# A change to a kernel

A Trainium2 kernel in Tile. Each change is traced through the code before it is run; then its result is given, and at the end why.

## The inputs

From the reference program:

~~~python
D_MODEL = 1024
BATCH = 1
SEQ = 2048
DEPTH = 1
HEAD_DIM = 64
HEADS_PER_GROUP = 8
DILATION_GROUPS = ((128, 1), (512, 4), (2048, 16))
N_GROUPS = len(DILATION_GROUPS)
ATTN_QKV_WIDTH = N_GROUPS * HEADS_PER_GROUP * HEAD_DIM
ATTN_OUT_WIDTH = HEADS_PER_GROUP * HEAD_DIM
BAND_BLOCK = 128
ROPE_THETA = 10000.0
LRU_WIDTH = 1024
LRU_BLOCKS = 16
LRU_BLOCK_WIDTH = LRU_WIDTH // LRU_BLOCKS
CONV_WIDTH = 4
LRU_C = 8.0
N_BRANCHES = 2
SPLIT_SIZES = (ATTN_QKV_WIDTH, ATTN_QKV_WIDTH, ATTN_QKV_WIDTH, ATTN_OUT_WIDTH,
               LRU_WIDTH, LRU_WIDTH, N_BRANCHES * D_MODEL)
IN_WIDTH = sum(SPLIT_SIZES)
SPLIT_POINTS = [int(v) for v in np.cumsum(SPLIT_SIZES)[:-1]]
DEEPNORM_ALPHA = (2.0 * DEPTH) ** 0.25
DEEPNORM_BETA = (8.0 * DEPTH) ** -0.25
LN_EPS = 1e-5
NEG_INF = -1e30
kernel_name = "hybrid_dilated_attn_rglru_deepnorm"
~~~

The reference program's inputs, by name, type and shape:

~~~text
x: float32 [1, 2048, 1024]
w_in: float32 [1, 1024, 9216]
b_in: float32 [1, 9216]
conv_w: float32 [1, 4, 1024]
conv_b: float32 [1, 1024]
lru_wr: float32 [1, 16, 64, 64]
lru_br: float32 [1, 1024]
lru_wi: float32 [1, 16, 64, 64]
lru_bi: float32 [1, 1024]
lru_lambda: float32 [1, 1024]
w_attn_proj: float32 [1, 512, 1024]
w_lru_proj: float32 [1, 1024, 1024]
w_out: float32 [1, 1024, 1024]
b_out: float32 [1, 1024]
ln_gain: float32 [1, 1024]
ln_bias: float32 [1, 1024]
~~~

## The kernel

This version passes the check below. Parts that the changes do not touch are left out, as marked.

~~~python
from contextlib import ExitStack
import concourse.bass as bass
import concourse.tile as tile
from concourse import mybir
from concourse.masks import make_identity
from concourse._compat import with_exitstack
F32 = mybir.dt.float32
F32R = mybir.dt.float32r
AF = mybir.ActivationFunctionType
ALU = mybir.AluOpType
PSUM = bass.MemoryType.PSUM
DRAM = bass.MemoryType.DRAM
P = 128
S = 2048
D = 1024
KT = 8
NCH = 4
CH = 512
HP = 4
NEG = 1e30
ALPHA = 2.0 ** 0.25
EPS = 1e-5
FT_Q, FT_K, FT_V = 0, 12, 24
FT_GA, FT_U, FT_GL, FT_MA, FT_MB = 36, 40, 48, 56, 64
@with_exitstack
def hybrid_block_kernel(ctx: ExitStack, tc: tile.TileContext, a: dict, out: bass.AP):
    nc = tc.nc
    sp, act, dve, pool, pe = nc.sync, nc.scalar, nc.vector, nc.gpsimd, nc.tensor
    def flat(t):
        return t.bitcast(F32)
    dram = ctx.enter_context(tc.tile_pool(name="dram", bufs=1, space=DRAM))
    ga_scr = dram.tile([4 * P, S], F32, name="ga_scr")
    o_scr = [[dram.tile([S, 132], F32, name=f"o_scr{g}{hp}") for hp in range(HP)] for g in range(3)]
    at_scr = dram.tile([4 * P, S], F32, name="at_scr")
    hb_scr = dram.tile([D, S], F32, name="hb_scr")
    mg_scr = dram.tile([2 * D, S], F32, name="mg_scr")
    yb_scr = dram.tile([D, S], F32, name="yb_scr")
    v_scr = [[dram.tile([S, 260], F32, name=f"v_scr{g}{j}") for j in range(2)] for g in range(3)]
    qk_scr = {(n, u): dram.tile([P, S], F32, name=f"{n}_scr{u}") for u in range(12) for n in ("qh", "ql", "k")}
    wl_scr = [dram.tile([P, 7, CH], F32, name=f"wl_scr{p}") for p in range(36)]
    u_scr = [dram.tile([P, CH], F32, name=f"u_scr{i}") for i in range(8)]
    cst = ctx.enter_context(tc.tile_pool(name="cst", bufs=1))
    ident = cst.tile([P, P], F32, name="ident")
    make_identity(nc, ident)
    mask = cst.tile([P, 256], F32, name="mask")
# ... lines 46 to 50 left out
    b72 = cst.tile([P, 72], F32, name="b72")
    pool.dma_start(b72[:, FT_V:], a["b_in"][:, FT_V:])
    pool.dma_start(b72[:, 0:FT_V], a["b_in"].rearrange("(h d) f -> d h f", h=2)[:, :, 0:FT_V])
    bh = cst.tile([P, 72], F32, name="bh")
    bn = cst.tile([P, 72], F32, name="bn")
    lr = cst.tile([P, 8, 8], F32, name="lr")
    pool.dma_start(lr, a["lru_vec"])
    brh = cst.tile([P, 2, 8], F32, name="brh")
    sp2 = cst.tile([P, 8], F32, name="sp2")
    def softplus():
        lam = lr[:, 7, :]
        t = [cst.tile([P, 8], F32, name=f"spt{i}") for i in range(4)]
# ... lines 63 to 76 left out
    X = ctx.enter_context(tc.tile_pool(name="X", bufs=1))
    def big(slot, shape, dt, name):
        return (Y if slot[0] == "Y" else Z if slot[0] == "Z" else X).tile(shape, dt, name=name, tag=slot)
    now = {"n": 0}
    late, pe_late = [], []
    def later(lag, fn):
        late.append((now["n"] + lag, fn))
    def pe_later(lag, fn):
        pe_late.append((now["n"] + lag, fn))
    def run(queue):
        due = [x for x in queue if x[0] <= now["n"]]
        queue[:] = [x for x in queue if x[0] > now["n"]]
        for _, fn in due:
            fn()
    E = mybir.EngineType
    ctx.enter_context(tc.manual_schedule(engines={E.PE, E.Activation, E.DVE, E.Pool, E.SP}))
    UNIT = {1: "A11", 2: "A12", 3: "S4", 4: "A22", 5: "S1", 6: "S2", 7: "S3"}
    BLK = {1: "B11", 2: "B21", 3: "B22", 4: "T4", 5: "T1", 6: "T2", 7: "T3"}
    XSLOT = {"B11": "X2", "B21": "X3", "T2": "X4", "T3": "X5", "T1": "X1", "T4": "X0", "B12": "X0", "B22": "XA"}
    PLAIN = [(fi, k, c) for c in range(2) for k in range(2) for fi in range(2)]
    MID, EDGE = (1, 6, 7, 5, 2, 4, 3), (1, 2, 6, 7, 4, 5, 3)
    stA = ctx.enter_context(ExitStack())
    sl_p = stA.enter_context(tc.tile_pool(name="sl_p", bufs=1))
    ps = stA.enter_context(tc.tile_pool(name="ps", bufs=2, space=PSUM))
    NS, NL = 32, 4
    TRACE = False
    vacant = list(range(NS))
    home = {}
    def take(name, dt=F32R):
        if not vacant:
            raise RuntimeError(f"no slot at {now['n']}: {[x[1].name if hasattr(x[1],'name') else x[1] for x in home.values()]} chains {len(chains)}")
        i = vacant.pop(0)
        t = sl_p.tile([P, CH], dt, tag=f"s{i}", name=name)
        home[id(t)] = (i, t)
        return t
    def give(*ts):
        for t in ts:
            vacant.append(home.pop(id(t))[0])
    def give_sent(*ts):
        for t in ts:
            later(2, lambda t=t: give(t))
    lo_vacant = list(range(NL))
    def take_lo(name):
        i = lo_vacant.pop(0)
        return i, sl_p.tile([P, 2, CH], F32R, tag=f"lo{i}", name=name)
    half_t = cst.tile([P, 1], F32, name="half_t")
    dve.memset(half_t, 0.5)
    one_t = cst.tile([P, 1], F32, name="one_t")
    dve.memset(one_t, 1.0)
    LEN = 2.75
    chains = []
    left = {}
    class Ask:
        def __init__(self, lag=1, need=0, keep=3, cond=None, **eng):
            self.lag, self.need, self.cond, self.eng = lag, need and need + keep, cond, eng
    def spend(**eng):
        for k, v in eng.items():
            left[k] = left.get(k, 0.0) - v
    def start_chain(gen, rank=0):
        chains.append([now["n"], next(gen), gen, now["n"] + rank])
        chains.sort(key=lambda ch: ch[3])
    def run_chains():
        for ch in list(chains):
            while True:
                t, ask, gen, rank = ch
                if now["n"] < t + ask.lag or len(vacant) < ask.need:
                    break
                if ask.cond and not ask.cond():
                    break
                if any(left[e] <= 0 for e in ask.eng):
                    break
                spend(**ask.eng)
                try:
                    ch[:] = [now["n"], next(gen), gen, rank]
                except StopIteration:
                    chains.remove(ch)
                    break
    XB = {}
    xr = {}
    def new_block(n):
        XB[n] = big(XSLOT[n], [P, 4, 2, CH], F32R, f"x{n}") if XSLOT[n] != "XA" else \
            sl_p.tile([P, 4, 2, CH], F32R, tag="XA", name=f"x{n}")
    def hi_lo(n, kk, src, eng=dve):
        t = XB[n][:, kk]
        act.activation(t[:, 0], src, AF.Copy)
        eng.tensor_tensor(out=t[:, 1], in0=src, in1=flat(t[:, 0]), op=ALU.subtract)
    def load_raw(b, c, kk, eng=sp):
        kx = kk + (4 if b[1] == "2" else 0)
        r = xr[b, kk] = take(f"x{b}{c}{kk}", F32)
        eng.dma_start(r, a["xT"][:, kx, c * CH:(c + 1) * CH])
    def drop_raw(b, kk):
        give(xr.pop((b, kk)))
    def tt(eng, out, in0, in1, op):
        eng.tensor_tensor(out=out, in0=in0, in1=in1, op=op)
    U, LO, raw = {}, {}, {}
    def load_w(s, n, eng=sp):
        r = raw[s, n] = take(f"w{n}_{s}", F32)
        eng.dma_start(r.rearrange("p (k f) -> p k f", f=P), w_part(s, "A21" if n[0] == "S" else n))
    def w_part(s, n):
        f = plan[s][1][int(n[1]) - 1][0]
        k = 4 * (int(n[2]) - 1)
        return a["w_in"][f, :, k:k + 4, :]
    def added(s, n, x):
        t = raw[s, n].rearrange("p (k f) -> p k f", f=P)
        pool.dma_start(t, w_part(s, x), accum_op=ALU.add)
    def sums(s):
        def add(n, x, y):
            t = raw[s, n] = take(f"{n}_{s}", F32)
            tt(dve, t, raw[s, x], raw[s, y], ALU.add)
        if plan[s][0]:
            add("S1", "S3", "A22")
        add("S2", "S1", "A11")
        add("S4", "S2", "A12")
        if plan[s][0]:
            tt(dve, raw[s, "S3"], raw[s, "S3"], raw[s, "A11"], ALU.add)
            spend(DVE=2.6)
        else:
            spend(DVE=1.8)
    def by_head(t, mixed=True):
        return t.rearrange("p (k d h) -> p k h d" if mixed else "p (k h d) -> p k h d", h=2, d=64)
    def prep_w(s, j):
        n = units_of(s)[j]
        r = raw.pop((s, n))
        h = take(f"h{n}_{s}")
        heads = by_head if plan[s][4] == "qk" else (lambda t, mixed=True: t)
        act.activation(heads(h), heads(r, False), AF.Copy)
        spend(ACT=.66)
        if (s, j // 2) not in LO:
            LO[s, j // 2] = take_lo(f"l{j}_{s}")
        l = LO[s, j // 2][1][:, j % 2]
        if plan[s][2] is None or not plan[s][0]:
            eng = pool if j % 2 == 0 and plan[s][2] else dve
            tt(eng, heads(l), heads(r, False), heads(flat(h)), ALU.subtract)
            if eng is pool:
                spend(POOL=1.55)
            else:
                spend(DVE=.93)
        give(r)
        U[s, n] = (h, l)
        if plan[s][2] and not plan[s][0] and (j % 2 or j == 6):
            jj = j - j % 2
            t = LO[s, j // 2][1][:, 0:j - jj + 1]
            later(2, lambda: sp.dma_start(wl_scr[plan[s][3]][:, jj:j + 1], flat(t)))
    def load_lo(s, j):
        t = LO[s, j // 2] = take_lo(f"l{j}_{s}")
        n = 1 if j == 6 else 2
        sp.dma_start(flat(t[1][:, 0:n]), wl_scr[plan[s][3]][:, j:j + n])
    def units_of(s):
        return ("A11", "A21", "A12", "A22") if plan[s][2] is None else [UNIT[p] for p in plan[s][2]]
    lo_, up_ = slice(0, 64), slice(64, P)
    CS = {}
    def blocks(t, g):
        return t.rearrange("p (r j) -> p j r", r=4 if g == 1 else 16)
# ... lines 230 to 258 left out
        hi = take("hi" + nm)
        act.activation(hi, flat(rp), AF.Copy, scale=0.125)
        dve.scalar_tensor_tensor(out=rp, in0=flat(rp), scalar=0.125, in1=flat(hi), op0=ALU.mult, op1=ALU.subtract)
        yield Ask()
        for t, part in ((hi, "qh"), (rp, "ql")):
# ... lines 264 to 270 left out
    vs_free = [sl_p.tile([P, 4, 130], F32, name=f"vs{j}") for j in range(2)]
# ... lines 272 to 275 left out
    def v_chain(vt, sgn, f, c):
        g, hp = divmod(f - FT_V, 4)
        st = {}
        def turn():
            tp = st["tp"] = ps.tile([P, 4, P], F32, tag="t", name=f"vtp{f}_{c}", bufs=2)
            for b in range(4):
                pe.transpose(tp[:, b, :], flat(vt)[:, b * P:(b + 1) * P], ident)
            give(vt)
# ... lines 284 to 294 left out
    def store_chain(t, dst):
        yield Ask()
        sp.dma_start(dst, t)
        give_sent(t)
    def mg_chain(y, sgn, f, c, bank=None):
        i = f - FT_MA
        if bank is None:
            yield Ask(lag=0, ACT=.66)
        act.activation(y, y if bank is None else bank, AF.Tanh, scale=0.5 * sgn, bias=bh[:, f:f + 1])
        if now["n"] >= base[NQ - 1]:
            act.dma_start(mg_scr[i * P:(i + 1) * P, c * CH:(c + 1) * CH], y)
            give(y)
            return
        yield Ask()
        sp.dma_start(mg_scr[i * P:(i + 1) * P, c * CH:(c + 1) * CH], y)
        give_sent(y)
# ... lines 311 to 313 left out
        act.activation(t, y, AF.Tanh, scale=0.5 * sgn, bias=bh[:, f:f + 1])
        act.activation(y, y, AF.Identity, scale=0.5 * sgn, bias=bh[:, f:f + 1])
# ... lines 316 to 332 left out
    lrn = cst.tile([P, 4, 8], F32, name="lrn")
    ubs = sl_p.tile([P, 8, 5, 5], F32, name="ubs")
    hst = sl_p.tile([P, 8, 2], F32, name="hst")
    dve.memset(ubs, 0.0)
    dve.memset(hst, 0.0)
    ub_free = [sl_p.tile([P, CH + 4], F32, name=f"ub{j}") for j in range(3)]
    GLG, GW = {}, {}
# ... lines 340 to 342 left out
    def lru(i, c, ub):
# ... lines 344 to 383 left out
        def gates():
            for j in range(2):
                g = ps.tile([P, CH], F32, tag="g", name=f"g{j}{nm}", bufs=2)
                pe.matmul(g, gw[:, 0, j], vh, start=True, stop=False)
                pe.matmul(g, gw[:, 0, j], vl, start=False, stop=False)
                pe.matmul(g, gw[:, 1, j], vh, start=False, stop=True)
                pg.append(g)
            give(vh, vl)
            if c in ((0, 3) if i in put_off else (1, 3)):
                give(GW[i])
# ... lines 394 to 400 left out
        act.activation(e, tr, AF.Exp, scale=sp2n[:, i:i + 1], bias=sp2n[:, i:i + 1])
        act.activation(e, e, AF.Identity, scale=0.5, bias=half_t)
        act.activation(tr, tr, AF.Tanh, scale=sp2[:, i:i + 1], bias=sp2[:, i:i + 1])
# ... lines 404 to 413 left out
        act.activation(tr, tr, AF.Identity, bias=one_t)
# ... lines 415 to 423 left out
        give(tr, s)
        if c == 1 and i in put_off:
            yield Ask(lag=0, need=1, keep=3)
            g = GLG[i, 1] = take("glg" + nm, F32)
# ... lines 428 to 430 left out
        g = GLG.pop((i, c))
        tt(pool, g, g, h, ALU.mult)
        give(h)
        yield Ask()
# ... lines 435 to 446 left out
    for h in range(2):
        for p, (kind, f0, f1) in enumerate(seq):
            plan.append((h, ((f0, kind), (f1, kind)), None if p < 2 else EDGE if p == len(seq) - 1 else MID, p, kind))
    NQ = len(plan)
    ticks = [8 if pl[2] is None else 7 for pl in plan]
    base = [sum(ticks[:s]) for s in range(NQ + 1)]
    def total(dst, bank, u, f, sgn, bias):
        if bias:
            b = (b72 if sgn > 0 else bn)[:, f:f + 1]
            dve.scalar_tensor_tensor(out=dst, in0=bank, scalar=b, in1=u, op0=ALU.add, op1=ALU.add)
        else:
            tt(dve, dst, bank, u, ALU.add)
    def result(s, fi, c, bank, u):
        kind = plan[s][4]
        f = plan[s][1][fi][0]
        sgn = -1.0 if fi else 1.0
        nm = f"{f}_{c}"
        if u is None:
            y = take("y" + nm, F32)
            spend(ACT=.7)
            start_chain(mg_chain(y, 1.0, f, c, bank))
            return
        if kind in ("qk", "v"):
            y = take("y" + nm)
            total(flat(y), bank, u, f, sgn, True)
            start_chain(qk_chain(y, f, c) if kind == "qk" else v_chain(y, sgn, f, c))
        elif kind == "mg":
            y = take("y" + nm, F32)
            total(y, bank, u, f, sgn, False)
            start_chain(mg_chain(y, sgn, f, c))
        elif kind == "ga" or not fi:
            y = take("y" + nm, F32)
            total(y, bank, u, f, sgn, False)
            start_chain(silu_chain(y, sgn, f, c))
        else:
            i = f - FT_U
            if c == 1 and i in put_off:
                y = take("y" + nm, F32)
                total(y, bank, u, f, sgn, True)
                act.activation(ubs[:, i, 2, 0:3], y[:, CH - 3:CH], AF.Copy)
                start_chain(store_chain(y, u_scr[i]))
                return
            ub = ub_free.pop(0)
            total(ub[:, 3:3 + CH], bank, u, f, sgn, True)
            start_chain(lru(i, c, ub), 7 if c % 2 else 0)
    def product(s, j):
        order = plan[s][2]
        if order is None:
            fi, k, c = PLAIN[j]
            n, x, first, last, end = f"A{fi + 1}{k + 1}", XB[f"B{k + 1}{c + 1}"], k == 0, k == 1, c == 1
        else:
            n, x, first, last, end = UNIT[order[j]], XB[BLK[order[j]]], True, True, True
        if first:
            Q["b"] = ps.tile([P, CH], F32, tag="q", name=f"q{j}_{s}", bufs=4)
            if order is None:
                Q["b", fi] = Q["b"]
        bank = Q["b"] if order else Q["b", fi]
        h, l = U[s, n]
        i = 0
        for kk in range(4):
            ks = slice(kk * P, (kk + 1) * P)
            for w, xx in ((h, 0), (h, 1), (l, 0)):
                pe.matmul(bank, w[:, ks], x[:, kk, xx], start=(first and i == 0), stop=(last and i == 11))
                i += 1
            if i == 6:
                run(pe_late)
        if end:
# ... lines 514 to 516 left out
            if u % 2 or u == 6:
                lo_vacant.append(LO.pop((s, u // 2))[0])
    def evacuate(s, j):
        half, _, order, _, _ = plan[s]
        b = Q["b"]
        c0, c1 = 2 * half, 2 * half + 1
        if order is None:
            fi, k, c = PLAIN[j]
            if k:
                result(s, fi, c0 + c, Q["b", fi], None)
            return
        pid = order[j]
        if pid == 1:
            Q["e"] = take(f"e{s}", F32)
            act.activation(Q["e"], b, AF.Copy)
        elif pid == 2:
            result(s, 0, c0, b, Q["e"])
        elif pid == 6:
            Q["u2"] = take(f"u{s}", F32)
            tt(dve, Q["u2"], Q["e"], b, ALU.subtract)
        elif pid == 7:
            Q["u3"] = take(f"v{s}", F32)
            tt(dve, Q["u3"], Q["u2"], b, ALU.add)
        elif pid == 5:
            result(s, 1, c1, b, Q["u3"])
            tt(dve, Q["u2"], Q["u2"], b, ALU.add)
        elif pid == 4:
            result(s, 1, c0, b, Q["u3"])
        else:
            result(s, 0, c1, b, Q["u2"])
        last = {"e": (2, 6), "u2": (3,), "u3": (4, 5)}
        for n, p in last.items():
            if pid in p and all(order.index(x) <= j for x in p):
                give(Q.pop(n))
    Q = {}
    COST = {1: dict(ACT=.66), 2: dict(DVE=.72), 6: dict(DVE=.72), 7: dict(DVE=.72), 5: dict(DVE=1.45), 4: dict(DVE=.72), 3: dict(DVE=.72)}
    events = {}
    def at(t, fn):
        events.setdefault(t, []).append(fn)
    for s in range(1, NQ):
        t0 = base[s] - (3 if plan[s][0] else 4)
        if plan[s][2] is None:
            for d, n in ((4, "A11"), (4, "A21"), (3, "A12"), (3, "A22")):
                at(t0 - d, lambda s=s, n=n: load_w(s, n))
            for j in range(4):
                at(t0 + j, lambda s=s, j=j: prep_w(s, j))
            continue
        if plan[s][0]:
            for d, n in ((5, "A11"), (5, "S3"), (4, "A22"), (4, "A12")):
                at(t0 - d, lambda s=s, n=n: load_w(s, n))
        else:
            for d, n in ((6, "S1"), (6, "S3"), (4, "A11"), (3, "A22"), (3, "A12")):
                at(t0 - d, lambda s=s, n=n: load_w(s, n))
            at(t0 - 4, lambda s=s: added(s, "S1", "A22"))
            at(t0 - 4, lambda s=s: added(s, "S3", "A11"))
        at(t0 - 1, lambda s=s: sums(s))
        for j in range(7):
            if plan[s][0] and j % 2 == 0:
                at(t0 + j - 1, lambda s=s, j=j: load_lo(s, j))
            at(t0 + j, lambda s=s, j=j: prep_w(s, j))
    for s, pl in enumerate(plan):
        if pl[0] and pl[4] == "ug":
            i = pl[1][1][0] - FT_U
            if i not in put_off:
                continue
            at(base[s] - 12, lambda i=i: start_chain(lru(i, 1, None)))
    def one_block(b, kk):
        if kk == 0:
            new_block(b)
        hi_lo(b, kk, xr[b, kk])
        spend(ACT=.6, DVE=.65)
    def block_sums(n):
        for kk in K4:
            r11, r12, r21, r22 = (xr[b, kk] for b in ("B11", "B12", "B21", "B22"))
            if n == "T1":
                tt(dve, r11, r11, r12, ALU.subtract)
            elif n == "T3":
                tt(dve, r12, r22, r12, ALU.subtract)
            elif n == "T2":
                tt(dve, r22, r11, r22, ALU.add)
            else:
                tt(dve, r21, r22, r21, ALU.subtract)
        spend(DVE=2.5)
    SUM_IN = {"T1": "B11", "T3": "B12", "T2": "B22", "T4": "B21"}
    def sum_block(n):
        new_block(n)
        for kk in K4:
            hi_lo(n, kk, xr[SUM_IN[n], kk])
        spend(ACT=2.2, DVE=2.5)
    def drop_block(n):
        for kk in K4:
            drop_raw(SUM_IN[n], kk)
    K4 = range(4)
    def sum_events(t):
        for d, fn, n in ((0, block_sums, "T1"), (1, block_sums, "T3"), (2, block_sums, "T2"), (3, block_sums, "T4"),
                         (4, sum_block, "T2"), (5, sum_block, "T3"), (6, sum_block, "T1")):
            at(t + d, lambda fn=fn, n=n: fn(n))
    E0 = base[len(seq)] - 7
    for d, b, c in ((2, "B11", 2), (4, "B21", 2), (7, "B12", 3), (9, "B22", 3)):
# ... lines 616 to 621 left out
    def drop_cs():
        for t in CS[0] + CS[1]:
            give(t)
    def load_cs(half):
        for k in range(2):
            c = 2 * half + k
            CS[k] = (take(f"cos{c}", F32), take(f"sin{c}", F32))
            for x in range(2):
                for t, n in zip(CS[k], ("cos", "sin")):
                    sp.dma_start(t[64 * x:64 * x + 64], a[n].rearrange("(h x i) s -> x i h s", h=2, x=2)[x][:, :, c * CH:(c + 1) * CH])
    at(12, lambda: load_cs(0))
    at(base[len(seq)] - 10, drop_cs)
    at(base[len(seq)] + 12, lambda: load_cs(1))
    USLOT = (("X4", "X3", "X2"), ("Y0", "X1", "X0"))
    VSLOT = {(0, 0): "X5", (2, 0): "Y1", (1, 0): "Y2", (0, 1): "X5", (2, 1): "Y1", (1, 1): "Y2"}
    zero = [False, False]
    B2 = {}
    units = {}
    def unit(u):
        return (0, 2, 1)[u % 3], u // 3
    def unit_parts(u):
        sl = USLOT[u % 2]
        g, hp = unit(u)
        q = {(n, h): qk_scr[n, 4 * g + hp].rearrange("(d h) s -> h d s", h=2)[h] for n in ("qh", "ql", "k") for h in range(2)}
        def k_part(h, hs, os):
            def fn():
                if h == 0:
                    units[u] = [None, big(sl[1], [P, 2, S], F32R, f"B{u}")]
                    if u < 2:
                        B2[u] = big(sl[2], [P, 2, S], F32R, f"C{u}")
                        pool.memset(flat(B2[u][up_, 0]), 0.0)
                        pool.memset(flat(B2[u][lo_, 1]), 0.0)
                    units[u].append(B2[u % 2])
                _, B1, b2 = units[u]
                sp.dma_start(flat(b2[hs, h]), q["k", h])
                def split(t):
                    if (u, h) == (0, 0):
                        act.activation(B1[hs, h, t], flat(b2[hs, h, t]), AF.Copy)
                        act.activation(B1[os, h, t], flat(B1[hs, h, t]), AF.Copy)
                        eng = dve
                    else:
                        pool.tensor_copy(B1[hs, h, t], flat(b2[hs, h, t]))
                        pool.tensor_copy(B1[os, h, t], flat(B1[hs, h, t]))
                        eng = pool
                    eng.tensor_tensor(out=b2[hs, h, t], in0=flat(b2[hs, h, t]), in1=flat(B1[hs, h, t]), op=ALU.subtract)
                later(3, lambda: split(slice(0, S // 2)))
                later(4, lambda: split(slice(S // 2, S)))
            return fn
        def q_part(hs, h, n):
            def fn():
                if (hs, h) == (lo_, 0):
                    units[u][0] = big(sl[0], [P, 2, S], F32R, f"A{u}")
                sp.dma_start(flat(units[u][0][hs, h]), q[n, h])
            return fn
        return [k_part(0, lo_, up_), k_part(1, up_, lo_), q_part(lo_, 0, "qh"), q_part(up_, 0, "ql"),
                q_part(lo_, 1, "ql"), q_part(up_, 1, "qh")]
    VT = {}
    def v_parts(g, j):
        src = v_scr[g][j]
        def part(i):
            def fn():
                if i == 0:
                    VT[g, j] = big(VSLOT[g, j], [P, 16, 260], F32, f"V{g}{j}")
                V = VT[g, j]
                if g == 0:
                    sp.dma_start(V[:, 4 * i:4 * i + 4], src[i * CH:(i + 1) * CH].rearrange("(n p) f -> p n f", p=P))
                elif g == 1:
                    sp.dma_start(V[:, 4 * i:4 * i + 4], src[i * CH:(i + 1) * CH].rearrange("(j r) f -> j r f", r=4))
                else:
                    sp.dma_start(V[:, 4 * i:4 * i + 4], src.rearrange("(i r) f -> i r f", r=16)[:, 4 * i:4 * i + 4])
            return fn
        return [part(i) for i in range(4)]
    def biases():
        dve.tensor_scalar(out=bh, in0=b72, scalar1=0.5, scalar2=None, op0=ALU.mult)
        dve.tensor_scalar(out=bn, in0=b72, scalar1=-1.0, scalar2=None, op0=ALU.mult)
    def scales():
        dve.tensor_scalar(out=brh, in0=lr[:, 5:7, :], scalar1=0.5, scalar2=None, op0=ALU.mult)
        dve.tensor_scalar(out=lrn, in0=lr[:, 0:4, :], scalar1=-1.0, scalar2=None, op0=ALU.mult)
        softplus()
        dve.tensor_scalar(out=sp2n, in0=sp2, scalar1=-2.0, scalar2=None, op0=ALU.mult)
    sp2n = cst.tile([P, 8], F32, name="sp2n")
    left.update(PE=0.0, ACT=0.0, DVE=0.0, POOL=0.0)
# ... lines 704 to 722 left out
    at(0, lambda: prep_w(0, 3))
    at(1, biases)
    at(2, lambda: [one_block("B12", kk) for kk in K4])
    at(3, lambda: [one_block("B22", kk) for kk in K4])
    sum_events(5)
    at(14, lambda: sum_block("T4"))
    for d, n in ((10, "T2"), (11, "T3"), (12, "T1"), (15, "T4")):
        at(d, lambda n=n: drop_block(n))
    at(13, scales)
    for t in sorted(early):
        for fn in early[t]:
            at(max(t, 0), fn)
    first, second, firstv = unit_parts(0), unit_parts(1), v_parts(0, 0)
    low = NS
    where = [(s, j) for s in range(NQ) for j in range(ticks[s])]
    for T, (s, j) in enumerate(where):
        now["n"] = T
        for k in ("PE", "ACT", "DVE", "POOL"):
            left[k] = min(left[k], 0.0) + LEN
        if plan[s][2]:
            spend(**COST[plan[s][2][j]])
        product(s, j)
        for fn in events.pop(T, []):
            fn()
        run(late)
        run_chains()
        if s == NQ - 1:
            for fn in ((), (), first[:2], first[2:], firstv, second[:1], second[1:2])[j]:
                fn()
        evacuate(s, j)
        low = min(low, len(vacant))
        if TRACE:
            print(T, s, j, plan[s][4], len(vacant), len(lo_vacant), len(chains), {k: round(v, 1) for k, v in left.items()})
    n = len(where)
    while chains or late or pe_late:
        now["n"] = n
        for k in left:
            left[k] = LEN
        run(pe_late)
        run(late)
        run_chains()
        n += 1
        assert n < len(where) + 60, (len(chains), late, pe_late)
    now["n"] = n
    assert not events, events
    stA.close()
    stB = ctx.enter_context(ExitStack())
    at_p = stB.enter_context(tc.tile_pool(name="at_p", bufs=2, reuse_waits="tile"))
    Y = stB.enter_context(tc.tile_pool(name="Y", bufs=1, reuse_waits="tile"))
    aps = stB.enter_context(tc.tile_pool(name="aps", bufs=2, space=PSUM, reuse_waits="tile"))
    def prev(g, n):
        if g == 0:
            return n - 1 if n >= 1 else None
        if g == 1:
            return n - 4 if n >= 4 else None
        return None
    st = {}
    def step_s(m):
        u, n = divmod(m, 16)
        g, _ = unit(u)
        A, B1, b2 = units[u]
        pv = prev(g, n)
        lo = 0 if pv is not None else P
        s = aps.tile([P, 2, 256], F32, tag="s", name=f"s{m}", bufs=3)
        if n % 4 == 0:
            st["osb"] = at_p.tile([P, 4, 132], F32, tag="osb", name=f"osb{m}", bufs=6)
        osb = st["osb"]
        for h in range(2):
            q = A[:, h, n * P:(n + 1) * P]
            for i, B in enumerate((B1, b2)):
                if g == 2:
                    k = B[:, h].rearrange("p (c r i) -> p r c i", c=4, r=16)[:, max(n - 1, 0):n + 1]
                elif pv is None:
                    k = B[:, h, n * P:(n + 1) * P]
                elif g == 0:
                    k = B[:, h, (n - 1) * P:(n + 1) * P]
                else:
                    c, r = divmod(n, 4)
                    k = B[:, h, (c - 1) * CH:(c + 1) * CH].rearrange("p (c r j) -> p r c j", c=2, r=4)[:, r]
                pe.matmul(s[:, h, (0 if g == 2 and n else lo):256], q, k, start=(i == 0), stop=(i == 1))
        p = at_p.tile([P, 2, 256], F32, tag="p", name=f"p{m}", bufs=5)
        for h in range(2):
            mm = osb[:, n % 4, 130 + h:131 + h]
            dve.tensor_tensor_reduce(out=p[:, h, lo:256], in0=s[:, h, lo:256], in1=mask[:, lo:256],
                                     scale=1.0, scalar=3e38, op0=ALU.add, op1=ALU.min, accum_out=mm)
            act.activation(p[:, h, lo:256], p[:, h, lo:256], AF.Exp, scale=-1.0, bias=mm)
        st["p", m] = (p, lo, osb)
    def step_t(m):
        p, lo, osb = st["p", m]
        pt = aps.tile([P, 4, P], F32, tag="t", name=f"pt{m}", bufs=3)
        ptb = at_p.tile([P, 4, P], F32, tag="pt", name=f"ptb{m}", bufs=3)
        for h in range(2):
            for x in range(lo // P, 2):
                pe.transpose(pt[:, 2 * h + x, :], p[:, h, x * P:(x + 1) * P], ident)
        dst, src = ptb, pt
        if lo:
            dst, src = (t.rearrange("p (h x) f -> p h x f", x=2)[:, :, 1, :] for t in (ptb, pt))
        if m % 3 == 1 or m % 3 and not 176 <= m < 187:
            act.activation(dst, src, AF.Copy)
        else:
            dve.tensor_copy(dst, src)
        st["t", m] = ptb
    def step_v(m):
        u, n = divmod(m, 16)
        g, hp = unit(u)
        V = VT[g, hp // 2]
        vo = 130 * (hp % 2)
        p, lo, osb = st.pop(("p", m))
        ptb = st.pop(("t", m))
        if n % 2 == 0:
            st["o"] = aps.tile([P, 2, 130], F32, tag="o", name=f"o{m}", bufs=2)
        o = st["o"]
        pv = prev(g, n)
        for h in range(2):
            for x in range(lo // P, 2):
                kb = n if x else pv
                pe.matmul(o[:, n % 2, h * 65:h * 65 + 65], ptb[:, 2 * h + x, :], V[:, kb, vo + h * 65:vo + h * 65 + 65],
                          start=(x == lo // P), stop=(x == 1))
        if n % 2:
            b = n % 4 - 1
            dve.tensor_copy(osb[:, b:b + 2, 0:130], o)
        if n % 4 == 3:
            dst = o_scr[g][hp]
            if g == 0:
                dst = dst[(n - 3) * P:(n + 1) * P].rearrange("(b q) f -> q b f", b=4)
            elif g == 1:
                c = n // 4
                dst = dst[c * CH:(c + 1) * CH].rearrange("(q r) f -> q r f", r=4)
            else:
                dst = dst.rearrange("(q r) f -> q r f", r=16)[:, n - 3:n + 1]
            later(2, lambda: act.dma_start(dst, osb))
    WL, WA, WO, HH, AT = {}, {}, {}, {}, {}
    cur = {"rc": at_p}
    def rc(name):
        return cur["rc"].tile([P, CH], F32, tag="rc", name=name, bufs=(4 if cur["rc"] is at_p else 6))
    def split(h, l, r, scale=None, eng=dve):
        if scale is None:
            act.activation(h, r, AF.Copy)
            eng.tensor_tensor(out=l, in0=r, in1=flat(h), op=ALU.subtract)
        else:
            act.activation(h, r, AF.Copy, scale=scale)
            dve.scalar_tensor_tensor(out=l, in0=r, scalar=scale, in1=flat(h), op0=ALU.mult, op1=ALU.subtract)
    def prep_wl(f):
        if f % 2 == 0:
            WL["t"] = big(("X2", "X0", "X1", "X5")[f // 2], [P, 2, 2, 8, P], F32R, f"wl{f}")
        t = WL[f] = WL["t"][:, f % 2]
        for j in range(2):
            ks = slice(4 * j, 4 * j + 4)
            r = rc(f"wlr{f}{j}").rearrange("p (k f) -> p k f", f=P)
            sp.dma_start(r, a["w_f1"][f, :, 4 + 4 * j:8 + 4 * j, :])
            later(1, lambda r=r, ks=ks: split(t[:, 0, ks], t[:, 1, ks], r, 0.5))
    def load_h(c, k):
        if k % 4 == 0:
            HH["t"] = big((("X3", "X4"), ("Z0", "Z1"))[c % 2][k // 4], [P, 4, 2, CH], F32R, f"h{c}{k}")
        t = HH[c, k] = HH["t"][:, k % 4]
        r = rc(f"hr{c}{k}")
        sp.dma_start(r, hb_scr[k * P:(k + 1) * P, c * CH:(c + 1) * CH])
        eng = pool if c == 0 else dve
        later(1 if c else 2, lambda: split(t[:, 0], t[:, 1], r, eng=eng))
    NB = 12 * 16
    for fn in second[2:] + v_parts(2, 0):
        fn()
    VORD = {0: (1, 0), 4: (0, 1), 5: (2, 1), 6: (1, 1)}
    loads = []
    for m in range(NB + 4):
        u, n = divmod(m, 16)
        run(late)
        if m < NB:
            step_s(m)
        if 3 <= m < NB + 3:
            step_t(m - 3)
        if m >= 4:
            step_v(m - 4)
        if n == 0 and 1 <= u <= 10:
            loads += unit_parts(u + 1)
        if n == 7 and u in VORD:
            loads += v_parts(*VORD[u])
        if loads:
            loads.pop(0)()
        if u == 11 and n in (1, 2):
            prep_wl(n - 1)
        if u == 11 and 3 <= n < 11:
            load_h(0, n - 3)
        now["n"] += 1
    now["n"] += 9
    run(late)
    stB.close()
    Z = ctx.enter_context(tc.tile_pool(name="Z", bufs=1, reuse_waits="tile"))
    rc_p = ctx.enter_context(tc.tile_pool(name="rc_p", bufs=6, reuse_waits="tile"))
    fp = ctx.enter_context(tc.tile_pool(name="fp", bufs=2, space=PSUM, reuse_waits="tile"))
    stC = ctx.enter_context(ExitStack())
    cb_p = stC.enter_context(tc.tile_pool(name="cb_p", bufs=3, reuse_waits="tile"))
    cur["rc"] = rc_p
    def gt(name):
        return rc_p.tile([P, CH], F32, tag="gt", name=name, bufs=3)
    def combine(c, hp):
        cs = slice(c * CH, (c + 1) * CH)
        nm = f"{c}{hp}"
        oc = cb_p.tile([P, 3, 4, 132], F32, tag="oc", name="oc" + nm)
        for g in range(3):
            sp.dma_start(oc[:, g], o_scr[g][hp][cs].rearrange("(j r) f -> j r f", r=4))
        mm = oc[:, :, :, 130:132]
        ov = [oc[:, g, :, 1:129] for g in range(3)]
        M = cb_p.tile([P, 4, 2], F32, tag="cM", name="cM" + nm)
        E_ = cb_p.tile([P, 3, 4, 2], F32, tag="cE", name="cE" + nm)
        L = cb_p.tile([P, 3, 4, 2], F32, tag="cL", name="cL" + nm)
        cg = {}
        def weights():
            dve.tensor_tensor(out=M, in0=mm[:, 0], in1=mm[:, 1], op=ALU.min)
            dve.tensor_tensor(out=M, in0=M, in1=mm[:, 2], op=ALU.min)
            for g in range(3):
                dve.tensor_tensor(out=E_[:, g], in0=M, in1=mm[:, g], op=ALU.subtract)
            act.activation(E_, E_, AF.Exp)
        def norm():
            ga = cb_p.tile([P, CH], F32, tag="ga", name="ga" + nm)
            sp.dma_start(ga, ga_scr[hp * P:(hp + 1) * P, cs])
            cg["ga"] = ga
            for g in range(3):
# ... lines 941 to 945 left out
            for g in range(3):
                dve.tensor_tensor(out=E_[:, g], in0=E_[:, g], in1=M, op=ALU.mult)
                o = ov[g].rearrange("p r (e d) -> p r e d", e=2)
                pool.tensor_tensor(out=o, in0=o, in1=E_[:, g].unsqueeze(3).broadcast_to([P, 4, 2, 64]), op=ALU.mult)
            pool.tensor_tensor(out=ov[0], in0=ov[0], in1=ov[1], op=ALU.add)
            pool.tensor_tensor(out=ov[0], in0=ov[0], in1=ov[2], op=ALU.add)
        def turn():
            tp = fp.tile([P, 4, P], F32, tag="ct", name="ctp" + nm, bufs=1)
            for r in range(4):
                pe.transpose(tp[:, r, :], oc[:, 0, r, 1:129], ident)
            def gate():
                ga = cg["ga"]
                gv = ga.rearrange("p (j r) -> p r j", r=4)
                dve.tensor_tensor(out=gv, in0=gv, in1=tp, op=ALU.mult)
                later(1, lambda: sp.dma_start(at_scr[hp * P:(hp + 1) * P, cs], ga))
            gate()
        later(1, weights)
        later(2, norm)
        pe_later(4, turn)
    def prep_wa(f):
        if f % 4 == 0:
            WA["t"] = big(("X3", "X4")[f // 4], [P, 4, 2, 4, P], F32R, f"wa{f}")
        t = WA[f] = WA["t"][:, f % 4]
        r = rc(f"war{f}").rearrange("p (k f) -> p k f", f=P)
        sp.dma_start(r, a["w_f1"][f, :, 0:4, :])
        later(1, lambda: split(t[:, 0], t[:, 1], r, 0.5))
    def prep_wo(k, j):
        if k % 2 == 0 and j == 0:
            WO["t"] = big(("Z2", "X0", "X1", "X5")[k // 2], [P, 2, 2, D], F32R, f"wo{k}")
        t = WO[k] = WO["t"][:, k % 2]
        cs = slice(j * CH, (j + 1) * CH)
        r = rc(f"wor{k}{j}")
        sp.dma_start(r, a["w_out"][k * P:(k + 1) * P, cs])
        later(1, lambda: split(t[:, 0, cs], t[:, 1, cs], r))
    def load_at(c, k):
        if k == 0:
            AT[c] = big("X2", [P, 4, 2, CH], F32R, f"at{c}")
        t = AT[c]
        r = rc(f"atr{c}{k}")
        sp.dma_start(r, at_scr[k * P:(k + 1) * P, c * CH:(c + 1) * CH])
        later(1, lambda: split(t[:, k, 0], t[:, k, 1], r))
    cmb = {3 + (3 * i) // 2: divmod(i, 4) for i in range(16)}
    wo = [(k, j) for k in range(8) for j in range(2)]
    GB = {}
    def load_gb(n):
        c, f = divmod(n, 8)
        GB[n] = gt(f"gB{n}")
        sp.dma_start(GB[n], mg_scr[D + f * P:D + (f + 1) * P, c * CH:(c + 1) * CH])
    def yb_job(n):
        c, f = divmod(n, 8)
        cs = slice(c * CH, (c + 1) * CH)
        run(late)
        if n + 1 < 32:
            load_gb(n + 1)
        yb = fp.tile([P, CH], F32, tag="y", name=f"yb{c}{f}", bufs=4)
        for k in range(8):
            xx = HH[c, k]
            pe.matmul(yb, WL[f][:, 0, k], xx[:, 0], start=(k == 0), stop=False)
            pe.matmul(yb, WL[f][:, 0, k], xx[:, 1], start=False, stop=False)
            pe.matmul(yb, WL[f][:, 1, k], xx[:, 0], start=False, stop=(k == 7))
            if k == 3:
                run(pe_late)
        gb = GB.pop(n)
        dve.scalar_tensor_tensor(out=gb, in0=gb, scalar=1.0, in1=yb, op0=ALU.add, op1=ALU.mult)
        later(1, lambda: sp.dma_start(yb_scr[f * P:(f + 1) * P, cs], gb))
        now["n"] += 1
    load_gb(0)
    for n in range(32):
        c, f = divmod(n, 8)
        if n < 6:
            prep_wl(n + 2)
# ... lines 1017 to 1027 left out
    for _ in range(5):
# ... lines 1029 to 1033 left out
    vx_p = ctx.enter_context(tc.tile_pool(name="vx_p", bufs=1, reuse_waits="tile"))
    vec = []
    for j in range(3):
        t = vx_p.tile([P, D], F32, name=f"vec{j}")
        sp.dma_start(t, a["vecs"][j:j + 1, :].broadcast_to([P, D]))
        vec.append(t)
    epst = cst.tile([P, 1], F32, name="epst")
    dve.memset(epst, EPS)
    ME, YG, XR, MS = {}, {}, {}, {}
    def load_ya(i):
        c, f = divmod(i, 8)
        cs = slice(c * CH, (c + 1) * CH)
        YG[i] = gt(f"gA{i}"), rc(f"ybr{i}")
        sp.dma_start(YG[i][0], mg_scr[f * P:(f + 1) * P, cs])
        sp.dma_start(YG[i][1], yb_scr[f * P:(f + 1) * P, cs])
    def ya_job(i):
        c, f = divmod(i, 8)
        if i + 2 < 32:
            load_ya(i + 2)
        ga, yb = YG.pop(i)
        ya = fp.tile([P, CH], F32, tag="y", name=f"ya{c}{f}", bufs=4)
        for k in range(4):
            xx = AT[c][:, k]
            pe.matmul(ya, WA[f][:, 0, k], xx[:, 0], start=(k == 0), stop=False)
            pe.matmul(ya, WA[f][:, 0, k], xx[:, 1], start=False, stop=False)
            pe.matmul(ya, WA[f][:, 1, k], xx[:, 0], start=False, stop=(k == 3))
# ... lines 1060 to 1063 left out
    def load_xr(tt):
        XR[tt] = vx_p.tile([P, D], F32, tag="x", name=f"x{tt}", bufs=3)
        sp.dma_start(XR[tt], a["x"][tt * P:(tt + 1) * P, :])
    def split_m(tt, ks=slice(0, 8)):
        c, b = divmod(tt, 4)
        m = ME[c][:, ks, b * P:(b + 1) * P]
        if ks.start == 0:
            MS[tt] = tuple(vx_p.tile([P, 8, P], F32R, tag=t, name=f"{t}{tt}", bufs=2) for t in ("mh", "ml"))
        mh, ml = (t[:, ks] for t in MS[tt])
        act.activation(mh, m, AF.Copy)
        dve.tensor_tensor(out=ml, in0=m, in1=flat(mh), op=ALU.subtract)
    def out_job(tt):
# ... lines 1076 to 1080 left out
        for hf in range(2):
            hs = slice(hf * CH, (hf + 1) * CH)
            z = fp.tile([P, CH], F32, tag="z", name=f"z{tt}{hf}", bufs=3)
# ... lines 1084 to 1092 left out
        st_ = cst.tile([P, 2, 6], F32, tag="st", name=f"st{tt}", bufs=2)
# ... lines 1094 to 1097 left out
        mv = cst.tile([P, 4], F32, tag="mv", name=f"mv{tt}", bufs=2)
# ... lines 1099 to 1129 left out
    def bring_at(c):
        for k in range(4):
            if c < NCH:
                load_at(c, k)
        now["n"] += 1
# ... lines 1135 to 1153 left out
    def ft(v):
        return v.reshape(8, P).T
    def blockdiag(w):
        z = np.zeros((8, P, P), w.dtype)
        for g in range(16):
            f, e = divmod(g, 2)
            z[f, 64 * e:64 * e + 64, 64 * e:64 * e + 64] = w[g]
        return z
# ... lines 1162 to 1178 left out
def kernel(**inputs):
# ... lines 1180 to 1185 left out
    arrays, aps = {}, {}
    for name, v in lay.items():
        arrays[f"in_{name}_dram"] = v
        aps[name] = nc.dram_tensor(f"in_{name}_dram", v.shape, _mybir.dt.from_np(v.dtype), kind="ExternalInput").ap()
    out = nc.dram_tensor("out_0_dram", (S, D), _mybir.dt.float32, kind="ExternalOutput").ap()
# ... lines 1191 to 1195 left out
~~~

## The check

Each version is built for the chip and then run in the instruction-level simulator with its race detector on. The run must end, and the outputs must be finite and agree with the reference within bounds. A version can fail by a data race, a semaphore race, a deadlock, NaN or inf, wrong values, a read of memory that it has not written, or a refusal by the build. The simulator fills memory that was never written with NaN and refuses most reads of bytes that still belong to an earlier tile. Tile gives a tile its slot at its first write; tiles of one tag take their slots in the order in which the code first writes them, while other ready work may be reordered; a deadlock over slots is found when the kernel is built.

## Change 1, to the kernel above

~~~diff
--- before.py
+++ after.py
@@ -572,7 +572,7 @@
         at(t0 - 1, lambda s=s: sums(s))
         for j in range(7):
             if plan[s][0] and j % 2 == 0:
-                at(t0 + j - 1, lambda s=s, j=j: load_lo(s, j))
+                at(t0 + (3 if s == NQ - 1 and j == 6 else j - 1), lambda s=s, j=j: load_lo(s, j))
             at(t0 + j, lambda s=s, j=j: prep_w(s, j))
     for s, pl in enumerate(plan):
         if pl[0] and pl[4] == "ug":
@@ -632,49 +632,47 @@
     at(12, lambda: load_cs(0))
     at(base[len(seq)] - 10, drop_cs)
     at(base[len(seq)] + 12, lambda: load_cs(1))
-    USLOT = (("X4", "X3", "X2"), ("Y0", "X1", "X0"))
-    VSLOT = {(0, 0): "X5", (2, 0): "Y1", (1, 0): "Y2", (0, 1): "X5", (2, 1): "Y1", (1, 1): "Y2"}
-    zero = [False, False]
-    B2 = {}
+    QSLOT, KSLOT = ("X3", "X1", "Y0"), ("X4", "Y3")
+    VSLOT = {(0, 0): "X0", (2, 0): "Y1", (1, 0): "Y2", (0, 1): "X0", (2, 1): "Y1", (1, 1): "Y2"}
+    KR = {}
     units = {}
     def unit(u):
         return (0, 2, 1)[u % 3], u // 3
-    def unit_parts(u):
-        sl = USLOT[u % 2]
+    def k_parts(u):
         g, hp = unit(u)
-        q = {(n, h): qk_scr[n, 4 * g + hp].rearrange("(d h) s -> h d s", h=2)[h] for n in ("qh", "ql", "k") for h in range(2)}
-        def k_part(h, hs, os):
+        src = qk_scr["k", 4 * g + hp].rearrange("(d h) s -> h d s", h=2)
+        def part(h, hs):
             def fn():
+                if h == 0 and u % 2 == 0:
+                    KR["t"] = big(("X2", "X5")[u // 2 % 2], [P, 2, S], F32R, f"C{u}")
                 if h == 0:
-                    units[u] = [None, big(sl[1], [P, 2, S], F32R, f"B{u}")]
-                    if u < 2:
-                        B2[u] = big(sl[2], [P, 2, S], F32R, f"C{u}")
-                        pool.memset(flat(B2[u][up_, 0]), 0.0)
-                        pool.memset(flat(B2[u][lo_, 1]), 0.0)
-                    units[u].append(B2[u % 2])
-                _, B1, b2 = units[u]
-                sp.dma_start(flat(b2[hs, h]), q["k", h])
-                def split(t):
-                    if (u, h) == (0, 0):
-                        act.activation(B1[hs, h, t], flat(b2[hs, h, t]), AF.Copy)
-                        act.activation(B1[os, h, t], flat(B1[hs, h, t]), AF.Copy)
-                        eng = dve
-                    else:
-                        pool.tensor_copy(B1[hs, h, t], flat(b2[hs, h, t]))
-                        pool.tensor_copy(B1[os, h, t], flat(B1[hs, h, t]))
-                        eng = pool
-                    eng.tensor_tensor(out=b2[hs, h, t], in0=flat(b2[hs, h, t]), in1=flat(B1[hs, h, t]), op=ALU.subtract)
-                later(3, lambda: split(slice(0, S // 2)))
-                later(4, lambda: split(slice(S // 2, S)))
+                    units[u] = [None, None, KR["t"][:, u % 2]]
+                sp.dma_start(flat(units[u][2][hs]), src[h])
             return fn
-        def q_part(hs, h, n):
+        return [part(0, lo_), part(1, up_)]
+    def k_split(u, x, fast=False):
+        if x == 0:
+            units[u][1] = big(KSLOT[u % 2], [P, S], F32R, f"B{u}")
+        def piece(t):
+            if unit(u)[0] == 2:
+                return t.rearrange("p (c x) -> p c x", c=4)[:, :, 256 * x:256 * x + 256]
+            return t[:, 1024 * x:1024 * x + 1024]
+        lo, hi = piece(units[u][2]), piece(units[u][1])
+        if fast:
+            act.activation(hi, flat(lo), AF.Copy)
+        else:
+            pool.tensor_copy(hi, flat(lo))
+        (dve if fast else pool).tensor_tensor(out=lo, in0=flat(lo), in1=flat(hi), op=ALU.subtract)
+    def q_parts(u):
+        g, hp = unit(u)
+        q = {n: qk_scr[n, 4 * g + hp].rearrange("(d h) s -> h d s", h=2) for n in ("qh", "ql")}
+        def part(x, h, n):
             def fn():
-                if (hs, h) == (lo_, 0):
-                    units[u][0] = big(sl[0], [P, 2, S], F32R, f"A{u}")
-                sp.dma_start(flat(units[u][0][hs, h]), q[n, h])
+                if (x, h) == (0, 0):
+                    units[u][0] = big(QSLOT[u % 3], [P, 2, S], F32R, f"A{u}")
+                sp.dma_start(flat(units[u][0][(lo_, up_)[h], x]), q[n][h])
             return fn
-        return [k_part(0, lo_, up_), k_part(1, up_, lo_), q_part(lo_, 0, "qh"), q_part(up_, 0, "ql"),
-                q_part(lo_, 1, "ql"), q_part(up_, 1, "qh")]
+        return [part(x, h, n) for x, n in enumerate(("qh", "ql")) for h in range(2)]
     VT = {}
     def v_parts(g, j):
         src = v_scr[g][j]
@@ -732,7 +730,8 @@
     for t in sorted(early):
         for fn in early[t]:
             at(max(t, 0), fn)
-    first, second, firstv = unit_parts(0), unit_parts(1), v_parts(0, 0)
+    firstv = v_parts(0, 0)
+    begin = {0: k_parts(0), 1: q_parts(0), 2: k_parts(1), 4: firstv[:1], 5: firstv[1:]}
     low = NS
     where = [(s, j) for s in range(NQ) for j in range(ticks[s])]
     for T, (s, j) in enumerate(where):
@@ -747,8 +746,10 @@
         run(late)
         run_chains()
         if s == NQ - 1:
-            for fn in ((), (), first[:2], first[2:], firstv, second[:1], second[1:2])[j]:
+            for fn in begin.get(j, ()):
                 fn()
+            if 3 <= j < 5:
+                k_split(0, j - 3, True)
         evacuate(s, j)
         low = min(low, len(vacant))
         if TRACE:
@@ -777,39 +778,45 @@
             return n - 4 if n >= 4 else None
         return None
     st = {}
-    def step_s(m):
-        u, n = divmod(m, 16)
+    def step_s(m0):
+        u, n0 = divmod(m0, 16)
         g, _ = unit(u)
-        A, B1, b2 = units[u]
-        pv = prev(g, n)
-        lo = 0 if pv is not None else P
-        s = aps.tile([P, 2, 256], F32, tag="s", name=f"s{m}", bufs=3)
-        if n % 4 == 0:
-            st["osb"] = at_p.tile([P, 4, 132], F32, tag="osb", name=f"osb{m}", bufs=6)
-        osb = st["osb"]
-        for h in range(2):
-            q = A[:, h, n * P:(n + 1) * P]
-            for i, B in enumerate((B1, b2)):
-                if g == 2:
-                    k = B[:, h].rearrange("p (c r i) -> p r c i", c=4, r=16)[:, max(n - 1, 0):n + 1]
-                elif pv is None:
-                    k = B[:, h, n * P:(n + 1) * P]
-                elif g == 0:
-                    k = B[:, h, (n - 1) * P:(n + 1) * P]
-                else:
-                    c, r = divmod(n, 4)
-                    k = B[:, h, (c - 1) * CH:(c + 1) * CH].rearrange("p (c r j) -> p r c j", c=2, r=4)[:, r]
-                pe.matmul(s[:, h, (0 if g == 2 and n else lo):256], q, k, start=(i == 0), stop=(i == 1))
-        p = at_p.tile([P, 2, 256], F32, tag="p", name=f"p{m}", bufs=5)
-        for h in range(2):
-            mm = osb[:, n % 4, 130 + h:131 + h]
-            dve.tensor_tensor_reduce(out=p[:, h, lo:256], in0=s[:, h, lo:256], in1=mask[:, lo:256],
-                                     scale=1.0, scalar=3e38, op0=ALU.add, op1=ALU.min, accum_out=mm)
-            act.activation(p[:, h, lo:256], p[:, h, lo:256], AF.Exp, scale=-1.0, bias=mm)
-        st["p", m] = (p, lo, osb)
+        A, hi, low = units[u]
+        bank = [aps.tile([P, 2, 256], F32, tag=f"s{h}", name=f"s{h}{m0}", bufs=2) for h in range(2)]
+        todo = []
+        for b in range(2):
+            n = n0 + b
+            pv = prev(g, n)
+            lo = 0 if pv is not None else P
+            for i, (x, B) in enumerate(((0, hi), (0, low), (1, hi))):
+                for h, hs in enumerate((lo_, up_)):
+                    if g == 2:
+                        k = B[hs].rearrange("p (c r i) -> p r c i", c=4, r=16)[:, max(n - 1, 0):n + 1]
+                    elif pv is None:
+                        k = B[hs, n * P:(n + 1) * P]
+                    elif g == 0:
+                        k = B[hs, (n - 1) * P:(n + 1) * P]
+                    else:
+                        c, r = divmod(n, 4)
+                        k = B[hs, (c - 1) * CH:(c + 1) * CH].rearrange("p (c r j) -> p r c j", c=2, r=4)[:, r]
+                    pe.matmul(bank[h][:, b, (0 if g == 2 and n else lo):256], A[hs, x, n * P:(n + 1) * P], k,
+                              start=(i == 0), stop=(i == 2))
+            todo.append((m0 + b, lo))
+        for m, lo in todo:
+            n = m % 16
+            if n % 4 == 0:
+                st["osb"] = at_p.tile([P, 4, 132], F32, tag="osb", name=f"osb{m}", bufs=6)
+            osb = st["osb"]
+            p = at_p.tile([P, 2, 256], F32, tag="p", name=f"p{m}", bufs=6)
+            for h in range(2):
+                mm = osb[:, n % 4, 130 + h:131 + h]
+                dve.tensor_tensor_reduce(out=p[:, h, lo:256], in0=bank[h][:, m % 2, lo:256], in1=mask[:, lo:256],
+                                         scale=1.0, scalar=3e38, op0=ALU.add, op1=ALU.min, accum_out=mm)
+                act.activation(p[:, h, lo:256], p[:, h, lo:256], AF.Exp, scale=-1.0, bias=mm)
+            st["p", m] = (p, lo, osb)
     def step_t(m):
         p, lo, osb = st["p", m]
-        pt = aps.tile([P, 4, P], F32, tag="t", name=f"pt{m}", bufs=3)
+        pt = aps.tile([P, 4, P], F32, tag="t", name=f"pt{m}", bufs=2)
         ptb = at_p.tile([P, 4, P], F32, tag="pt", name=f"ptb{m}", bufs=3)
         for h in range(2):
             for x in range(lo // P, 2):
@@ -880,21 +887,25 @@
         eng = pool if c == 0 else dve
         later(1 if c else 2, lambda: split(t[:, 0], t[:, 1], r, eng=eng))
     NB = 12 * 16
-    for fn in second[2:] + v_parts(2, 0):
+    for fn in q_parts(1) + v_parts(2, 0) + k_parts(2):
         fn()
     VORD = {0: (1, 0), 4: (0, 1), 5: (2, 1), 6: (1, 1)}
     loads = []
     for m in range(NB + 4):
         u, n = divmod(m, 16)
         run(late)
-        if m < NB:
+        if m < NB and m % 2 == 0:
             step_s(m)
         if 3 <= m < NB + 3:
             step_t(m - 3)
         if m >= 4:
             step_v(m - 4)
-        if n == 0 and 1 <= u <= 10:
-            loads += unit_parts(u + 1)
+        if 1 <= n <= 2 and u <= 10:
+            k_split(u + 1, n - 1)
+        if n == 0 and 1 <= u <= 9:
+            loads += k_parts(u + 2)
+        if n == 0 and u <= 9:
+            loads += q_parts(u + 2)
         if n == 7 and u in VORD:
             loads += v_parts(*VORD[u])
         if loads:
~~~

### Trace

1. Hunks in order.
- H1: for `s == NQ - 1`, `load_lo(s, 6)` moves from `t0 + 5` to `t0 + 3`; touches `lo_vacant`, tags `lo0..lo3`.
- H2: new tags `QSLOT` (X3, X1, Y0), `KSLOT` (X4, Y3), raw k in X2/X5 (two units per tile), V of group 0 in X0. `k_parts`, `k_split`, `q_parts` replace `unit_parts`; the memsets go.
- H3: `begin` places loads at ticks 0, 1, 2, 4, 5 of the last pair.
- H4: `k_split(0, j - 3, True)` at j = 3, 4.
- H5: `step_s` handles two blocks; PSUM tags `s0`, `s1` (bufs 2), K=64 matmuls, three per group; `p` bufs 6; PSUM `t` bufs 2.
- H6: loads before and inside the attention loop.

2. H1. Does `take_lo` find a slot? With `t0 = base - 3`, `load_lo` runs for j = 0, 2, 4 at base-4, base-2, base, and j = 6 now at base. Releases follow `if u % 2 or u == 6`, with `u` defined in left-out lines of `product`; `prep_w` order suggests u = j. Pair s-1 frees at base-6, -4, -2, -1. At tick base, `product` (j = 0) frees nothing; pairs 0 and 1 of s are held, and j = 4 and 6 take two more: four of `NL = 4`. `prep_w(s, 4)` at base+1 finds its LO. It fits exactly.

3. Slots of X, last pair with EDGE = (1, 2, 6, 7, 4, 5, 3). Last reads: j0 B11 (X2), j1 B21 (X3), j2 T2 (X4), j3 T3 (X5), j4 T4 (X0), j5 T1 (X1), j6 B22 (XA). `product(s, j)` precedes `begin` in each tick. C0 into X2 at j0, A0 into X3 at j1, `k_parts(1)` into C0[:, 1] at j2, B0 into X4 at j3, V00 into X0 at j4. Each first write follows the last reader of the earlier tile. `q_parts(1)` takes X1 after the loop. The SP DMAs waiting for slots depend only on PE products whose weights were issued earlier.

4. Were the scratch tensors written? `k_parts(0)` now reads `qk_scr["k", 0]` at j0 instead of j2, and `k_parts(1)` unit (g 2, hp 0) at j2 instead of j5 and j6. The order `seq` and the stores of `qk_chain` are left out. The printed `mg_chain` tests `now["n"] >= base[NQ - 1]`, which marks the last pair as mg, and `load_cs(1)` falls at `base[len(seq)] + 12`. The timing of the qk stores is not decidable from printed lines.

5. Y does not exist until stB. First uses of the tags of Y: A2 (Y0) at m=0, B1 (Y3) at m=1, V10 (Y2) at m=7, V20 (Y1) just before the loop; all after `Y = ...`. `k_parts(2)` takes X5 (2//2 % 2 = 1), free since T3.

6. SBUF in stB. X: V in X0 is 16·260·4 = 16640 B, formerly in X5, which later holds only 16384 B tiles; X total 5·16384 + 16640 = 98560, unchanged. Y: Y0 16384, Y1 and Y2 16640 each, Y3 8192 = 57856. `at_p`: osb 6·2112 = 12672, p 6·2048 = 12288, pt 6144, rc 8192 = 39296. Sum 195712 plus `cst` (ident 512, mask 1024, small vectors, about 4 KiB) gives about 195 KiB against about 208 usable. In stA X0 grows by 256 B and X5 remains 16384 there in pool terms; the pool total is the same.

7. PSUM in stB: s0 2, s1 2, t 2, o 2 = 8 banks; each s tile is 512 fp32, one bank. Full, not over.

8. Row tiles. h=0 reads `A[lo_]`, `B[lo_]`; h=1 reads partitions 64..127 of both operands, so the two are different row tiles. The Trainium skill, "PSUM — Partial Sum Buffer", states that different row tiles must not write one bank at once. `bank[h]` gives each its own tile. Within `bank[h]`, b=0 completes i = 0..2 before b=1 starts, and matmuls complete in program order; b=1's `start` clears bits only, so b=0's data stays. All DVE reads are traced after all twelve matmuls.

9. Values. `A[hs, 0]` holds qh, `A[hs, 1]` ql of head h, k of head h sits on the same half. Sum: qh·khi + qh·klo + ql·khi. The old code formed that plus nothing from the zeroed half: head 0 had qh·khi + ql·khi from B1 and qh·klo from b2. Identical, so the memsets are no longer needed. For g=2, n≥1 columns 0:256 are written and 128:256 read; n=0 writes 128:256 only.

10. `k_split` coverage. g≠2: halves of 1024 columns. g=2: four chunks of 512, columns 256x..256x+256 each; x = 0, 1 cover all 2048. `B` is created at x=0, both pieces written at n = 1, 2 of unit u-1, read from unit u. The in-place subtract has identical in and out patterns. The Pool copy and subtract touch the same partitions. Fast form: ACT copy then DVE subtract, inputs both from partition 0.

11. Slot rotation in the loop. B(u+1) is written at u, n=1; its tag last held B(u-1), last read at m = 16(u-1)+14. B2 takes X4 at u=1 after B0. Q: A(u+2) at u, previous holder A(u-1): A3 in X3 at u=1 after A0, A4 in X1 at u=2. Raw k: `k_parts(u+2)` at u. C4 (X2) at u=2, after C0 (units 0, 1); k3 into C2[:, 1] at u=1, with `KR["t"]` = C2; C6 (X5) at u=4 after unit 3; C8 X2 at u=6; C10 X5 at u=8, k11 at u=9. `k_split(u+1)` finds `units[u+1]` made one unit earlier. Loads pop one per m: six in n = 0..5, four V parts in n = 7..10.

12. V01 in X0 at u=4, n=7 follows V00's last read (unit 3, m = 67 < 71). Its readers are units 6, 9. At u=11, `prep_wl(0)` takes X2: C8's last reader is unit 9. `load_h(0, 0)` at n=3 takes X3: A9 done. k=4 at n=7 takes X4: B10 done; unit 11 uses Y0 (11 % 3 = 2), Y3, X5. `prep_wl` for X0, X1, X5 comes after stB.

13. `p` depth. At even m, `step_s` writes p(m), p(m+1) before `step_t(m-3)`; p(m-4) was consumed at m-1. Live: m-3..m+1, five of six. `step_t(m-3)` and `step_v(m-4)` always find their entries; the last `step_s(190)` covers 191. `pt` with two banks: each is copied in the same call. `ptb` lives one step of three buffers. `osb`: the `later(2, ...)` stores fire only after the loop or as `now` advances each m; six buffers cover 24 blocks.

14. Names. `low` inside `step_s` is local. `zero`, `first`, `second`, `B2` are gone; printed code does not use them, and `early` in left-out lines is built before `first`.

15. Weighing. No fault follows from the printed lines. The riskiest new access is the pair of row-tiled matmul streams into PSUM, closed by `tag=f"s{h}"` giving each head its bank; next is the exact fit of `lo` slots at tick base. The earlier read of `qk_scr` rests on unseen lines. The version is expected to pass.

Verdict before the run: it passes the check (chance of passing: 70 in 100).

### Result

The version passed the check. It also gave the right result on a Trainium2 chip.

## Why change 1 passed

A near version failed with a data race:

~~~text
PsumBankConflict: PSUM bank conflict (core 0): PE WRITE(s0_14101) and the earlier PE WRITE(s0_14101) both use PSUM bank 0, partitions 0-31, and nothing orders them: the earlier instruction is PE instruction #6482 and engine PE is only synchronized with PE instructions through #6444. PSUM collision: two Tensor Engine matmuls from different row tiles (stationary operands at SBUF partitions 0 and 64, tiling mode 64x128) write the same PSUM bank quadrant (partitions 0-127 and 0-127) without ordering. The PE array runs different row tiles of one tiling mode concurrently; on trn2 this is NRT error 1004 (PSUM_COLLISION) at 4 or more fp32 columns per matmul and silently wrong sums at 1-2 columns.
[cut]
~~~

From that version to this one (the hunks that bear on the fault; 6 others are left out):

~~~diff
--- before.py
+++ after.py
@@ -784,38 +779,43 @@
         return None
     st = {}
-    def step_s(m):
-        u, n = divmod(m, 16)
+    def step_s(m0):
+        u, n0 = divmod(m0, 16)
         g, _ = unit(u)
-        A, B1, b2 = units[u]
-        pv = prev(g, n)
-        lo = 0 if pv is not None else P
-        s = aps.tile([P, 2, 256], F32, tag="s", name=f"s{m}", bufs=3)
-        if n % 4 == 0:
-            st["osb"] = at_p.tile([P, 4, 132], F32, tag="osb", name=f"osb{m}", bufs=6)
-        osb = st["osb"]
-        for h in range(2):
-            q = A[:, h, n * P:(n + 1) * P]
-            hs = (lo_, up_)[h]
-            for i, (qq, B) in enumerate(((q, B1[:, h]), (q[hs], b2[hs]))):
-                if g == 2:
-                    k = B.rearrange("p (c r i) -> p r c i", c=4, r=16)[:, max(n - 1, 0):n + 1]
-                elif pv is None:
-                    k = B[:, n * P:(n + 1) * P]
-                elif g == 0:
-                    k = B[:, (n - 1) * P:(n + 1) * P]
-                else:
-                    c, r = divmod(n, 4)
-                    k = B[:, (c - 1) * CH:(c + 1) * CH].rearrange("p (c r j) -> p r c j", c=2, r=4)[:, r]
-                pe.matmul(s[:, h, (0 if g == 2 and n else lo):256], qq, k, start=(i == 0), stop=(i == 1))
-        p = at_p.tile([P, 2, 256], F32, tag="p", name=f"p{m}", bufs=5)
-        for h in range(2):
-            mm = osb[:, n % 4, 130 + h:131 + h]
-            dve.tensor_tensor_reduce(out=p[:, h, lo:256], in0=s[:, h, lo:256], in1=mask[:, lo:256],
-                                     scale=1.0, scalar=3e38, op0=ALU.add, op1=ALU.min, accum_out=mm)
-            act.activation(p[:, h, lo:256], p[:, h, lo:256], AF.Exp, scale=-1.0, bias=mm)
-        st["p", m] = (p, lo, osb)
+        A, hi, low = units[u]
+        bank = [aps.tile([P, 2, 256], F32, tag=f"s{h}", name=f"s{h}{m0}", bufs=2) for h in range(2)]
+        todo = []
+        for b in range(2):
+            n = n0 + b
+            pv = prev(g, n)
+            lo = 0 if pv is not None else P
+            for i, (x, B) in enumerate(((0, hi), (0, low), (1, hi))):
+                for h, hs in enumerate((lo_, up_)):
+                    if g == 2:
+                        k = B[hs].rearrange("p (c r i) -> p r c i", c=4, r=16)[:, max(n - 1, 0):n + 1]
+                    elif pv is None:
+                        k = B[hs, n * P:(n + 1) * P]
+                    elif g == 0:
+                        k = B[hs, (n - 1) * P:(n + 1) * P]
+                    else:
+                        c, r = divmod(n, 4)
+                        k = B[hs, (c - 1) * CH:(c + 1) * CH].rearrange("p (c r j) -> p r c j", c=2, r=4)[:, r]
+                    pe.matmul(bank[h][:, b, (0 if g == 2 and n else lo):256], A[hs, x, n * P:(n + 1) * P], k,
+                              start=(i == 0), stop=(i == 2))
+            todo.append((m0 + b, lo))
+        for m, lo in todo:
+            n = m % 16
+            if n % 4 == 0:
+                st["osb"] = at_p.tile([P, 4, 132], F32, tag="osb", name=f"osb{m}", bufs=6)
+            osb = st["osb"]
+            p = at_p.tile([P, 2, 256], F32, tag="p", name=f"p{m}", bufs=6)
+            for h in range(2):
+                mm = osb[:, n % 4, 130 + h:131 + h]
+                dve.tensor_tensor_reduce(out=p[:, h, lo:256], in0=bank[h][:, m % 2, lo:256], in1=mask[:, lo:256],
+                                         scale=1.0, scalar=3e38, op0=ALU.add, op1=ALU.min, accum_out=mm)
+                act.activation(p[:, h, lo:256], p[:, h, lo:256], AF.Exp, scale=-1.0, bias=mm)
+            st["p", m] = (p, lo, osb)
     def step_t(m):
         p, lo, osb = st["p", m]
-        pt = aps.tile([P, 4, P], F32, tag="t", name=f"pt{m}", bufs=3)
+        pt = aps.tile([P, 4, P], F32, tag="t", name=f"pt{m}", bufs=2)
         ptb = at_p.tile([P, 4, P], F32, tag="pt", name=f"ptb{m}", bufs=3)
         for h in range(2):
~~~

The riskiest place is the score matmuls in `step_s`. Each now contracts over 64 partitions, `A[hs, x, ...]` against `B[hs]`, so head 0 (`lo_`) and head 1 (`up_`) are different row tiles.

The deciding rule is that two row tiles of one tiling mode must not write the same PSUM bank quadrant unordered. The message states it, and the Trainium skill, "PSUM — Partial Sum Buffer", agrees. The line `tag=f"s{h}"` keeps it. Each `bank[h]` is 2·256 = 512 fp32, one bank, and only one row tile writes it. Blocks b=0 and b=1 share that bank in program order, and the second `start` clears bits, not data. PSUM `t` drops to `bufs=2`, so `s0`, `s1`, `t` and `o` total 8 banks.

The near version kept a single `s` tile with `s[:, h, ...]` for both heads and added the operand pair `(q[hs], b2[hs])`. The message names `s0_14101`, bank 0, stationary operands at partitions 0 and 64, mode 64x128. These are the `i == 1` matmuls of h=0 and h=1 at m=0, the only 64-partition matmuls that write the tile named `s0`. On trn2 the message gives error 1004 for such widths; no chip run of that version is shown.

The original kernel also shared `s` between heads. There every matmul spanned 128 partitions, with the unused halves of `B2` zeroed by `pool.memset`, so no second row tile existed.

The trace in hindsight. Step 8 decided it: it named the row tiles and closed them with `bank[h]`, the line the near version lacks.

Two details are false. Step 6, "X5 remains 16384": X5 held V at 16640 B before and shrinks by 256 B as X0 grows by 256 B; the total 98560 stands. Step 11, "six in n = 0..5": that holds for u = 1 to 9; u = 0 queues only the four `q_parts(2)` loads.

Step 2 guessed u = j in `product`, and steps 4 and 14 rested on left-out lines. The pass and the chip result settle the four-slot `lo` fit and the earlier `qk_scr` reads.

To carry over. When a change cuts matmuls to 64 partitions with operands starting at 0 and at 64, check that each start partition writes its own PSUM tile, since disjoint columns of one bank still collide. Then recount the 8 banks.
